# A change to a kernel

A Trainium2 kernel in Tile for eight cores. Each change is traced through the code before it is run; then its result is given, and at the end why.

## The inputs

From the reference program:

~~~python
D_MODEL = 1024
BATCH = 1
SEQ = 128
DEPTH = 1
DEC_BATCH = 1
DEC_SEQ = 1024
PAST_LEN = 128
GRID_W = 64
CHUNK = 128
D_G = 1024
G_HEADS = 8
G_DIM = D_G // G_HEADS
D_RNN = 1024
LRU_HEADS = 16
LRU_DIM = D_RNN // LRU_HEADS
CONV_W = 4
CONV_PAD_L = 2
LRU_C = 8.0
D_FF = 4 * D_MODEL
N_MOD = 6
EPS = 1e-6
SPLITS = [D_G, 2 * D_G, 2 * D_G + D_RNN, 2 * D_G + 2 * D_RNN, 2 * D_G + 2 * D_RNN + D_MODEL]
IN_COLS = 2 * D_G + 2 * D_RNN + 2 * D_MODEL
kernel_name = "hybrid_gmlp_rglru_diffusion_step"
_drawn_inputs = setup_float32
def setup_float32(seed: int = 0) -> dict:
    key = jax.random.key(0)
    ks = jax.random.split(key, 32)
    nrm = lambda k, s, sc: jax.random.normal(k, s, jnp.float32) * sc
    p_lam = jax.random.uniform(ks[20], (DEPTH, 2, D_RNN), jnp.float32, 0.9, 0.999)
    return {
        'x_prompt': nrm(ks[0], (BATCH, SEQ, D_MODEL), 1.0),
        'x_sample': nrm(ks[1], (DEC_BATCH, DEC_SEQ, D_MODEL), 1.0),
        'state_lru': nrm(ks[2], (DEC_BATCH, DEPTH, 2, D_RNN), 0.5),
        'c': nrm(ks[3], (DEC_BATCH, D_MODEL), 1.0),
        'c_ctx': nrm(ks[4], (D_MODEL,), 1.0),
        'w_ada': nrm(ks[5], (DEPTH, D_MODEL, N_MOD * D_MODEL), 0.5 * D_MODEL ** -0.5),
        'b_ada': nrm(ks[6], (DEPTH, N_MOD * D_MODEL), 0.01),
        'g_pre_mix': 1.0 + nrm(ks[7], (DEPTH, D_MODEL), 0.05),
        'g_post_mix': 1.0 + nrm(ks[8], (DEPTH, D_MODEL), 0.05),
        'g_pre_mlp': 1.0 + nrm(ks[9], (DEPTH, D_MODEL), 0.05),
        'g_post_mlp': 1.0 + nrm(ks[10], (DEPTH, D_MODEL), 0.05),
        'w_in': nrm(ks[11], (DEPTH, D_MODEL, IN_COLS), D_MODEL ** -0.5),
        'g_sgu': 1.0 + nrm(ks[12], (DEPTH, D_G), 0.05),
        'w_sp': nrm(ks[13], (DEPTH, G_HEADS, CHUNK, CHUNK), CHUNK ** -0.5),
        'b_sp': 1.0 + nrm(ks[14], (DEPTH, G_HEADS, CHUNK), 0.05),
        'conv_w': nrm(ks[15], (DEPTH, CONV_W, D_RNN), CONV_W ** -0.5),
        'conv_b': nrm(ks[16], (DEPTH, D_RNN), 0.01),
        'w_ra': nrm(ks[17], (DEPTH, 2, LRU_HEADS, LRU_DIM, LRU_DIM), LRU_DIM ** -0.5),
        'b_ra': nrm(ks[18], (DEPTH, 2, D_RNN), 0.1),
        'w_ri': nrm(ks[19], (DEPTH, 2, LRU_HEADS, LRU_DIM, LRU_DIM), LRU_DIM ** -0.5),
        'b_ri': nrm(ks[21], (DEPTH, 2, D_RNN), 0.1),
        'lam': jnp.log(p_lam) - jnp.log1p(-p_lam),
        'w_br_g': nrm(ks[22], (DEPTH, D_G, D_MODEL), D_G ** -0.5),
        'w_br_r': nrm(ks[23], (DEPTH, D_RNN, D_MODEL), D_RNN ** -0.5),
        'w_out': nrm(ks[24], (DEPTH, D_MODEL, D_MODEL), D_MODEL ** -0.5),
        'w_ff1': nrm(ks[25], (DEPTH, D_MODEL, D_FF), D_MODEL ** -0.5),
        'w_ff2': nrm(ks[26], (DEPTH, D_FF, D_MODEL), D_FF ** -0.5),
    }
def setup_float32(seed=0):
    import zlib
    import numpy as np
    out = dict(_drawn_inputs(seed))
    spreads = {}
    factors = {'state_lru': 7.429,
     'g_post_mix': 4.33,
     'g_pre_mlp': 3.628,
     'g_post_mlp': 4.108,
     'g_sgu': 7.947,
     'b_sp': 8.0,
     'b_ra': 2.868}
    for name, (base, spread) in spreads.items():
        noise = np.random.default_rng([zlib.crc32(name.encode()), seed]).standard_normal(out[name].shape)
        drawn = base * np.exp(spread * noise) if base else spread * noise
        out[name] = __import__('jax').numpy.asarray(drawn.astype(out[name].dtype))
    for name, factor in factors.items():
        out[name] = (out[name] * factor).astype(out[name].dtype)
    return out
def setup_inputs():
    return {k: jnp.asarray(v).astype(jnp.bfloat16) for k, v in setup_float32(0).items()}
~~~

## The kernel

This version passes the check below. Parts that the changes do not touch are left out, as marked.

~~~python
from contextlib import ExitStack
from concourse import mybir, bass
from concourse.libnrt import PhysicalAddress, get_dma_mask_from_physical, logical_to_physical_core_id
from concourse.masks import make_identity
BF = mybir.dt.bfloat16
F32 = mybir.dt.float32
AF = mybir.ActivationFunctionType
OP = mybir.AluOpType
ET = mybir.EngineType
AX = ("core_a", "core_b", "hbm")
EPS = 1e-6
def input_shard_spec():
    return {
        "c": (None, AX),
        "c_ctx": (AX,),
        "w_ada": (None, AX, None),
        "state_lru": (None, None, None, AX),
        "g_sgu": (None, AX),
        "w_sp": (None, AX, None, None),
        "b_sp": (None, AX, None),
        "conv_w": (None, None, AX),
        "conv_b": (None, AX),
# ... lines 23 to 30 left out
def kernel(tc, ins, outs):
    nc = tc.nc
    P = 128
    NO = 144
    NH = (64, 80)
    HL = ((0, 64), (64, 144))
    FL = ((0, 88), (88, 144))
    pid = nc.partition_id()
    SYNC = mybir.DependencyInfo(mybir.DependencyClass.Sync, mybir.DependencyReason.DATA)
    xp, xsamp = ins["x_prompt"][0], ins["x_sample"][0]
    out_p, out_s, out_st = outs[0][0], outs[1][0], outs[2][0, 0]
    with ExitStack() as es:
        cst = es.enter_context(tc.sbuf_pool(name="cst", bufs=1))
        big = es.enter_context(tc.sbuf_pool(name="big", bufs=1))
        ps = es.enter_context(tc.psum_pool(name="ps", bufs=1))
        def zbank(dt=F32, name="zb"):
            return ps.tile([P, 512 if dt == F32 else 1024], dt, name=name, tag="z", bufs=6)
        def sbank(shape, dt=F32, name="sbk"):
            return ps.tile(shape, dt, name=name, tag="s", bufs=2)
        sx_all = cst.tile([P, 8, 2], F32, name="sx_all")
        ss_all = cst.tile([P, 8, 9], F32, name="ss_all")
        ag_all = cst.tile([P, 8, 2, NO], BF, name="ag_all")
        yg_all = cst.tile([P, 8, NO], BF, name="yg_all")
        yr_all = cst.tile([P, 8, NO], BF, name="yr_all")
        h2p = [cst.tile([P, 8, n], BF, name=f"h2p{i}") for i, n in enumerate(NH)]
        fr = [cst.tile([P, 8, hi - lo], BF, name=f"fr{i}") for i, (lo, hi) in enumerate(FL)]
        st_all = cst.tile([2, 8, P], BF, name="st_all")
        tok_all = cst.tile([P, 8, 1], F32, name="tok_all")
        wbr2 = [big.tile([P, 8, 1024], BF, name=f"wb{i}") for i in range(2)]
        wbg, wbr = wbr2
        mod1_all = wbr[:, :, 0:64].bitcast(F32)
        mod2_all = wbr[:, :, 64:192].bitcast(F32)
# ... lines 63 to 66 left out
        sems = list(cc.sems)
        es.enter_context(tc.manual_schedule(engines={ET.PE, ET.Activation, ET.DVE, ET.Pool, ET.SP}))
        def allgather(dst, src, sem, pat="R p f -> S p R f"):
            inc = cc.remote_dma_broadcast_einops(dst[:], src[:], remote_sem=sem, repeat=pat)
            cc.wait_inc(sem, inc, acquire=[dst[:]])
        def alltoall(dst, src, sem, pat="R p S f -> S p R f"):
            inc = cc.remote_dma_broadcast_einops(dst[:], src[:], remote_sem=sem, rearrange=pat)
            cc.wait_inc(sem, inc, acquire=[dst[:]])
        def arms():
            for arm in tc.SwitchCoreId([ET.Pool], n=128):
                me = arm.logical % 8
                def target(r):
                    pd = logical_to_physical_core_id(arm.logical - me + r, arm.node_id_4 & 1, trn_type="TRN2")
                    pa = PhysicalAddress.from_phys(pd)
                    return dict(pid=pa.pnc, routing_id=pa.rid, dma_engine_mask=get_dma_mask_from_physical(arm.pa.phys, pd))
                yield me, target
        def to_partner(dst, src, sem):
            for me, target in arms():
                cc.remote_dma(dst[:], src, remote_sem=sem, **target(me ^ 1))
            cc.wait_inc(sem, 16, acquire=[dst[:]])
        chain = []
        def bigload(out, in_, depth=3, after=None):
            d = nc.sync.dma_start(out=out, in_=in_)
            if len(chain) >= depth:
                tc.add_manual_dep(d.ins, chain[-depth].ins.name, SYNC, reason="load depth")
            if after is not None:
                tc.add_manual_dep(d.ins, after.ins.name, SYNC, reason="leave the queues to the exchange")
            chain.append(d)
        U, V, XR, GR, GA, GB = range(6)
        rvc = cst.tile([4, P], BF, name="rvc")
        rvb = cst.tile([56, P], BF, name="rvb")
        rv2 = cst.tile([11, P], BF, name="rv2")
        rv3 = cst.tile([24, P], BF, name="rv3", tag="rvb")
# ... lines 100 to 103 left out
        ada1 = [big.tile([P, 1024], BF, name=f"ada1{m}", tag=f"w{6 + m}") for m in range(2)]
# ... lines 105 to 108 left out
        xt = big.tile([P, 9, 1024], BF, name="xt", tag="xt")
        xo_row = big.tile([P, 1024], BF, name="xo_row", tag="th2")
        nc.sync.dma_start(out=xo_row[:], in_=xsamp[bass.ds(pid * 128, 128), :])
        nc.sync.dma_start(out=xt[:, 8], in_=xp)
        XS = xsamp.rearrange("(i p) d -> p i d", p=P)
        wsrc = ins["w_in"][0].rearrange("(k p) n -> p k n", p=P)
        win = [big.tile([P, 8, P], BF, name=f"win{m}", tag=f"w{m}") for m in range(6)]
        def load_w(m):
            bigload(win[m][:], wsrc[:, :, bass.ds(pid * 128 + m * 1024, 128)])
# ... lines 118 to 123 left out
        xo_rowp = big.tile([16, 1024], BF, name="xo_rowp", tag="th3")
        bigload(xo_rowp[:], xp[bass.ds(pid * 16, 16), :])
        load_w(GA)
        ada2 = big.tile([P, 4096], BF, name="ada2", tag="ada2")
        load_w(U)
        for h in range(2):
            bigload(ada2[:, 2048 * h:2048 * h + 2048], wada[:, 2048 + 2048 * h:4096 + 2048 * h])
        load_w(GB)
        load_w(GR)
        for j, nm in enumerate(("g_post_mix", "g_pre_mlp", "g_post_mlp")):
            nc.sync.dma_start(out=rv3[8 * j:8 * j + 8, :], in_=ins[nm][0].rearrange("(k p) -> k p", p=P))
        def load_br(t, nm):
            src = ins[nm][0].rearrange("(k p) n -> p k n", p=P)
            for h in range(4):
                bigload(t[:, 2 * h:2 * h + 2], src[:, 2 * h:2 * h + 2])
        load_br(wbg, "w_br_g")
        wout = [big.tile([P, 1024], BF, name=f"wout{k}", tag=f"w{k}") for k in (6, 7)]
        ident = cst.tile([P, P], BF, name="ident")
        make_identity(nc, ident[:])
        ones = cst.tile([P, P], BF, name="ones")
        nc.vector.memset(ones[:], 1.0)
        mhalf = cst.tile([P, 16], F32, name="mhalf")
        nc.vector.memset(mhalf[:], -0.5)
        epst = cst.tile([P, 1], F32, name="epst")
        nc.vector.memset(epst[:], EPS)
        wblk = cst.tile([P, 4, P], BF, name="wblk")
        nc.vector.memset(wblk[:], 0.0)
        rowt = cst.tile([P, 256], BF, name="rowt")
        nc.vector.memset(rowt[:], 0.0)
        xrb = big.tile([P, 1158], BF, name="xrb", tag="xrb")
# ... lines 154 to 161 left out
        warm = cst.tile([P, 1], F32, name="warm")
        tpc = sbank([P, 4], BF, "tpc")
        nc.tensor.transpose(tpc[:], rvc[:], ident[0:4, 0:4])
        v4 = cst.tile([P, 4], F32, name="v4")
        nc.vector.tensor_copy(v4[:], tpc[:])
        thc = cst.tile([P, 2], F32, name="thc")
        nc.scalar.activation(thc[:], v4[:, 0:2], AF.Tanh, scale=0.5)
        lam = v4[:, 2:4]
        sp = cst.tile([P, 8], F32, name="sp")
        nc.vector.tensor_scalar(sp[:, 0:2], lam, -1.0, None, OP.mult)
        tch = cst.tile([P, 2], F32, name="tch")
        nc.vector.scalar_tensor_tensor(tch[:], thc[:], 1.0, v4[:, 0:2], OP.add, OP.mult)
        nc.vector.tensor_tensor(sp[:, 2:4], lam, sp[:, 0:2], OP.min)
        scT = cst.tile([P, 2], BF, name="scT")
# ... lines 176 to 180 left out
        v1 = cst.tile([P, 56], F32, name="v1")
        nc.vector.tensor_copy(v1[:], tpb[:])
        cs = cst.tile([P, 2], F32, name="cs")
        ncs = cst.tile([P, 2], F32, name="ncs")
        def modpart(w, n, dst):
            for t in range(n):
                nc.tensor.matmul(dst[:, 2 * t:2 * t + 2], lhsT=w(t), rhs=scT[:], start=True, stop=True, skip_group_check=True)
        pm1 = sbank([P, 32], name="pm1")
        modpart(lambda t: ada1[t // 8][:, 128 * (t % 8):128 * (t % 8) + 128], 16, pm1)
        m1p = cst.tile([P, 32], F32, name="m1p", tag="mp")
        nc.vector.tensor_copy(m1p[:], pm1[:])
        allgather(mod1_all, m1p, sems[0])
        ssx = cst.tile([P, 3], F32, name="ssx")
        rsx = cst.tile([P, 9], F32, name="rsx")
        junk = big.tile([P, 2, 1024], BF, name="junk", tag="L5")
# ... lines 196 to 205 left out
        wsp = cst.tile([P, P], BF, name="wsp", tag="wsp")
# ... lines 207 to 209 left out
        xo = big.tile([P, 8, NO], BF, name="xo")
# ... lines 211 to 222 left out
        v2 = cst.tile([P, 35], F32, name="v2")
# ... lines 224 to 226 left out
        hS = big.tile([P, 8, 1152], BF, name="hS", tag="hS")
        xs = [big.tile([P, 2, 1024], BF, name=f"xs{j}", tag=f"L{j}") for j in range(5)]
        def xst(i):
            return xs[i // 2][:, i % 2]
        def scale_x(i, act=False):
            if act:
                nc.scalar.activation(xst(i), xt[:, i], AF.Copy, scale=rsx[:, i:i + 1])
            else:
                nc.vector.tensor_scalar(xst(i), xt[:, i], rsx[:, i:i + 1], None, OP.mult)
        A1 = cst.tile([P, 8, 2], F32, name="A1")
        m1 = cst.tile([P, 16, 2], F32, name="m1", tag="ms")
        def evict(k, lo, hi, c, src, act):
            if act:
                nc.scalar.activation(hS[:, k, lo:hi], src, AF.Identity, scale=A1[:, k, c:c + 1], bias=m1[:, k, c:c + 1])
            else:
                nc.vector.tensor_scalar(hS[:, k, lo:hi], src, A1[:, k, c:c + 1], m1[:, k, c:c + 1], OP.mult, OP.add)
        def modsum(dst, src, o):
            nc.vector.tensor_reduce(dst.rearrange("p n c -> p (n c)"), src.rearrange("p r n -> p n r"), mybir.AxisListType.X, OP.add)
            nc.vector.tensor_tensor(dst, dst, v1[:, o:o + dst.shape[1]].unsqueeze(2).broadcast_to(list(dst.shape)), OP.add)
# ... lines 246 to 255 left out
        def tr_bank(i0, j):
            tp = zbank(BF)
            tpv = tp[:].rearrange("p (k t) -> p k t", k=2)
            for k in range(2):
                for i in range(4):
                    nc.tensor.transpose(tpv[:, k, 128 * i:128 * i + 128], xst(i0 + i)[:, 128 * (2 * j + k):128 * (2 * j + k) + 128], ident[:])
            return tpv
# ... lines 263 to 274 left out
        PIECES = ((0, 512), (512, 1024), (1024, 1152))
        def zpiece(m, lo, hi):
            zp = zbank()
            for k in range(8):
                nc.tensor.matmul(zp[:, 0:hi - lo], lhsT=win[m][:, k, :], rhs=hS[:, k, lo:hi], start=(k == 0), stop=(k == 7))
            return zp
        W = 1155
        xr_ps = {}
        def xr_mm(j):
            xr_ps[j] = zpiece(XR, *PIECES[j])
        def xr_ev(j):
            lo, hi = PIECES[j]
            off = 2 + lo if lo < 1024 else 1029
            nc.scalar.copy(xrb[:, off:off + hi - lo], xr_ps[j][:, 0:hi - lo])
        gv = big.tile([P, 9, P], BF, name="gv", tag="gv")
        gsq = big.tile([P, 9, P], BF, name="gsq", tag="gsq")
        ssv = cst.tile([P, 9], F32, name="ssv")
        v_ps = {}
        def v_mm(c0, c1):
            zp = zbank()
            for c in range(c0, c1):
                for k in range(8):
                    nc.tensor.matmul(zp[:, 128 * (c - c0):128 * (c - c0) + 128], lhsT=hS[:, k, 128 * c:128 * c + 128],
                                     rhs=win[V][:, k, :], start=(k == 0), stop=(k == 7))
            v_ps[c0] = zp
        def v_ev(c0, c1):
            nc.scalar.activation(gv[:, c0:c1], v_ps[c0][:, 0:128 * (c1 - c0)].rearrange("p (c f) -> p c f", f=P), AF.Gelu_apprx_tanh)
# ... lines 302 to 307 left out
        dg = cst.tile([P, 4, P], BF, name="dg")
        for k in range(4):
            nc.vector.tensor_scalar(dg[:, k], ident[:], convw[:, k:k + 1], None, OP.mult)
        hb = cst.tile([P, 4], F32, name="hb")
# ... lines 312 to 317 left out
        xc = big.tile([P, W], BF, name="xc", tag="xc")
        GP = ((0, 512), (512, 1024), (1024, W))
        def conv(j):
            lo, hi = GP[j]
            zp = zbank()
            for k in range(4):
                nc.tensor.matmul(zp[:, 0:hi - lo], lhsT=dg[:, k], rhs=xrb[:, lo + k:hi + k], start=(k == 0), stop=(k == 3))
            nc.vector.tensor_scalar(xc[:, lo:hi], zp[:, 0:hi - lo], convb, None, OP.add)
        th = [big.tile([P, W], F32, name=f"th{g}", tag=f"L{2 + g}") for g in range(2)]
        th += [big.tile([P, W], BF, name=f"th{g}", tag=f"th{g}") for g in (2, 3)]
        def gate(g, j):
            lo, hi = GP[j]
            gp = zbank()
            nc.tensor.matmul(gp[:, 0:hi - lo], lhsT=wblk[:, g, :], rhs=xc[:, lo:hi], start=True, stop=True)
            nc.scalar.activation(th[g][:, lo:hi], gp[:, 0:hi - lo], AF.Tanh, bias=hb[:, g:g + 1], scale=0.5)
# ... lines 333 to 354 left out
        wspT = cst.tile([P, P], BF, name="wspT")
# ... lines 356 to 358 left out
        gbc = cst.tile([P, P], BF, name="gbc", tag="wsp")
# ... lines 360 to 362 left out
        m2p = cst.tile([P, 64], F32, name="m2p", tag="mp")
# ... lines 364 to 366 left out
        vn = big.tile([P, 9, P], BF, name="vn", tag="vn")
        nc.gpsimd.tensor_tensor(vn[:], gv[:], gbc[:].unsqueeze(1).broadcast_to([P, 9, P]), OP.mult)
        nc.vector.tensor_copy(m2p[:], pm2[:])
        allgather(mod2_all, m2p, sems[3])
        for d in range(2):
            nc.vector.scalar_tensor_tensor(th[2 + d][:], th[2 + d][:], 1.0, xc[:], OP.add, OP.mult)
        av = [big.tile([P, W], F32, name=f"av{d}", tag=f"L{d}") for d in range(2)]
        ty = [big.tile([P, W], F32, name=f"ty{d}", tag=f"L{4 + d}") for d in range(2)]
        ag = big.tile([P, 8, 2, NO], BF, name="ag", tag="ag")
        yg = big.tile([P, 8, NO], BF, name="yg", tag="yg")
        yr = big.tile([P, 8, NO], BF, name="yr", tag="yr")
        gu = big.tile([P, 1152], BF, name="gu", tag="gu")
        ggr = big.tile([P, 1152], BF, name="ggr", tag="ggr")
        def slots(t, lo, hi):
            return t[:, lo // 128:hi // 128, 0:128] if lo < 1024 else t[:, :, 128:144]
        def pview(ap, lo):
            return ap.rearrange("p (s t) -> p s t", t=128 if lo < 1024 else 16)
        for d in range(2):
            nc.scalar.activation(ty[d][:], th[d][:], AF.Tanh, bias=cs[:, d:d + 1], scale=cs[:, d:d + 1])
        for d in range(2):
            nc.scalar.activation(av[d][:], th[d][:], AF.Exp, bias=ncs[:, d:d + 1], scale=ncs[:, d:d + 1])
        def decay(d):
            nc.vector.tensor_tensor(th[d][:], av[d][:], av[d][:], OP.mult)
            nc.vector.scalar_tensor_tensor(ty[d][:], th[d][:], 1.0, ty[d][:], OP.add, OP.mult)
        def raw_z(dst, m, idx):
            lo, hi = PIECES[idx]
            zp = zpiece(m, lo, hi)
            if dst is ag:
                nc.vector.tensor_copy(slots(ag[:, :, 0], lo, hi), pview(zp[:, 0:hi - lo], lo))
            else:
                nc.vector.tensor_copy(dst[:, lo:hi], zp[:, 0:hi - lo])
        raw_z(ag, GA, 0)
        raw_z(ag, GA, 1)
        decay(0)
        raw_z(ag, GA, 2)
        decay(1)
        tpv3 = sbank([P, 24], BF, "tpv3")
        nc.tensor.transpose(tpv3[:], rv3[:], ident[0:24, 0:24])
        nc.vector.tensor_copy(v2[:, 0:24], tpv3[:])
        rv = cst.tile([P, 9], F32, name="rv")
        nc.vector.tensor_reduce(rv[:], ss_all[:].rearrange("p r c -> p c r"), mybir.AxisListType.X, OP.add)
        nc.vector.tensor_scalar(rv[:], rv[:], 1.0 / 1024, EPS, OP.mult, OP.add)
        nc.gpsimd.tensor_tensor(rv[:], rv[:], mhalf[:, 0:9], OP.pow)
        M2 = cst.tile([P, 32, 2], F32, name="M2", tag="ms")
        modsum(M2[:], mod2_all, 16)
        load_br(wbr, "w_br_r")
        coef = cst.tile([P, 4, 8, 2], F32, name="coef")
        def vecb(o):
            return v2[:, o:o + 8].unsqueeze(2).broadcast_to([P, 8, 2])
        nc.vector.scalar_tensor_tensor(coef[:, 0], M2[:, 0:8], 0.5, vecb(0), OP.mult, OP.mult)
        nc.vector.tensor_copy(coef[:, 1], M2[:, 8:16])
        nc.vector.scalar_tensor_tensor(coef[:, 2], M2[:, 16:24], 1.0, vecb(8), OP.add, OP.mult)
        nc.vector.tensor_tensor(coef[:, 3], M2[:, 24:32], vecb(16), OP.mult)
        raw_z(gu, U, 0)
        raw_z(gu, U, 1)
        raw_z(gu, U, 2)
        for c in range(9):
            nc.vector.tensor_scalar(vn[:, c], vn[:, c], rv[:, c:c + 1], None, OP.mult)
        for d in range(2):
            nc.scalar.activation(ty[d][:], ty[d][:], AF.Sqrt, scale=0.25)
        def spatial(idx):
            lo, hi = PIECES[idx]
            c0, c1 = lo // 128, hi // 128
            n = c1 - c0
            zp = zbank()
            nc.tensor.matmul(zp[:, 0:128 * n], lhsT=ones[:], rhs=rowt[:, 0:128].unsqueeze(1).broadcast_to([P, n, P]), start=True, stop=False,
                             skip_group_check=True)
            for c in range(c0, c1):
                nc.tensor.matmul(zp[:, 128 * (c - c0):128 * (c - c0) + 128], lhsT=vn[:, c], rhs=wspT[:], start=False, stop=(c == c1 - 1),
                                 skip_group_check=True)
            return zp
        hv = [big.tile([P, W], BF, name=f"hv{d}", tag=f"L{2 + d}") for d in range(2)]
        def scan(d):
            a, b, h, h0 = av[d], ty[d], hv[d], v2[:, 33 + d:34 + d]
            if d == 0:
                nc.vector.tensor_tensor_scan(h[:, 0:1024], a[:, 0:1024], b[:, 0:1024], h0, OP.mult, OP.add)
                nc.vector.tensor_tensor_scan(h[:, 1027:W], a[:, 1027:W], b[:, 1027:W], 0.0, OP.mult, OP.add)
            else:
                nc.vector.tensor_tensor_scan(h[:, 1023::-1], a[:, 1023::-1], b[:, 1023::-1], h0, OP.mult, OP.add)
                nc.vector.tensor_tensor_scan(h[:, W - 1:1026:-1], a[:, W - 1:1026:-1], b[:, W - 1:1026:-1], 0.0, OP.mult, OP.add)
        def drive(d):
            nc.vector.scalar_tensor_tensor(ty[d][:], ty[d][:], 0.5e-6, th[2 + d][:], OP.max, OP.mult)
        drive(0)
        scan(0)
        nc.scalar.activation(gu[:], gu[:], AF.Gelu_apprx_tanh)
        for idx in range(3):
            lo, hi = PIECES[idx]
            zp = zpiece(GB, lo, hi)
            nc.scalar.activation(slots(ag[:, :, 1], lo, hi), pview(zp[:, 0:hi - lo], lo), AF.Tanh, scale=0.5)
        nc.scalar.activation(ag[:, :, 0], ag[:, :, 0], AF.Tanh, scale=0.5)
        sps = [spatial(idx) for idx in range(3)]
        for idx in range(3):
            lo, hi = PIECES[idx]
            nc.vector.tensor_tensor(slots(yg, lo, hi), pview(gu[:, lo:hi], lo), pview(sps[idx][:, 0:hi - lo], lo), OP.mult)
        drive(1)
        alltoall(yg_all, yg, sems[5])
        alltoall(ag_all, ag, sems[4], "R p S j f -> S p R j f")
        for idx in range(3):
            lo, hi = PIECES[idx]
            zp = zpiece(GR, lo, hi)
            nc.scalar.activation(ggr[:, lo:hi], zp[:, 0:hi - lo], AF.Gelu_apprx_tanh)
        nc.scalar.activation(warm[:], epst[:], AF.Sqrt)
        scan(1)
        st2 = cst.tile([P, 2], BF, name="st2")
        nc.vector.tensor_tensor(hv[0][:, 0:1024], hv[0][:, 0:1024], hv[1][:, 0:1024], OP.add)
        nc.vector.tensor_copy(st2[:, 0:1], hv[0][:, W - 1:W])
        nc.vector.tensor_copy(st2[:, 1:2], hv[1][:, 1027:1028])
        nc.vector.tensor_tensor(hv[0][:, 1027:W], hv[0][:, 1027:W], hv[1][:, 1027:W], OP.add)
        for lo, hi in ((0, 1024), (1024, 1152)):
            o = lo if lo == 0 else 1027
            yr_op = nc.vector.tensor_tensor(slots(yr, lo, hi), pview(hv[0][:, o:o + hi - lo], lo), pview(ggr[:, lo:hi], lo), OP.mult)
        alltoall(yr_all, yr, sems[6])
        worder = (6, 7, XR, V, GA, GB, U, GR)
        wout += [big.tile([P, 1024], BF, name=f"wout{k}", tag=f"w{k}") for k in worder[2:]]
        src = ins["w_out"][0].rearrange("(k p) n -> p k n", p=P)
        ff1 = big.tile([P, 8, 2048], BF, name="ff1")
        ff2 = [big.tile([P, 8, 1024], BF, name=f"ff2{h}", tag=("xt", "hS")[h]) for h in range(2)]
        src1 = ins["w_ff1"][0].rearrange("(k p) n -> p k n", p=P)
        src2 = ins["w_ff2"][0].rearrange("(k p) n -> p k n", p=P)
        for k in range(7):
            bigload(wout[k][:], src[:, k])
        bigload(wout[7][:], src[:, 7], after=yr_op)
        for k in range(8):
            bigload(ff1[:, k], src1[:, k])
        for h in range(8):
            bigload(ff2[h // 4][:, 2 * (h % 4):2 * (h % 4) + 2], src2[:, 2 * h:2 * h + 2])
        cx = [big.tile([P, 8, NO], dt, name=f"cx{q}", tag=tg) for q, (dt, tg) in
              enumerate(((F32, "L4"), (F32, "L5"), (F32, "ag"), (BF, "xc")))]
        for q in (0, 2, 1, 3):
            nc.gpsimd.tensor_copy(cx[q][:, :, 0:128], coef[:, q, :, 0:1].broadcast_to([P, 8, 128]))
            nc.gpsimd.tensor_copy(cx[q][:, :, 128:144], coef[:, q, :, 1:2].broadcast_to([P, 8, 16]))
        def full(dt, name, tag):
            return big.tile([P, 8, NO], dt, name=name, tag=tag)
        TB1, TB2 = full(F32, "tb1", "L0"), full(F32, "tb2", "L1")
        X1, TT = full(F32, "x1", "L2"), full(F32, "t", "L3")
        MGT, SQ = full(BF, "mg", "gu"), full(BF, "sq", "gv")
        H2 = [big.tile([P, 8, n], BF, name=f"h2{i}", tag=("vn", "gsq")[i]) for i, n in enumerate(NH)]
        def stage(lhs, rhs, nk, n, m0, m1):
            zp = zbank()
            for m in range(m0, m1):
                for k in range(nk):
                    nc.tensor.matmul(zp[:, (m - m0) * n:(m - m0 + 1) * n], lhsT=lhs(k, m), rhs=rhs(k), start=(k == 0), stop=(k == nk - 1))
            return zp[:, 0:(m1 - m0) * n].rearrange("p (m t) -> p m t", t=n)
        def cols(w):
            return lambda k, m: w[:, k, 128 * m:128 * m + 128]
        MG = (((0, 8),), ((0, 4), (4, 8)))
        def branch(t, w, src, j, i, g):
            (lo, hi), (m0, m1) = HL[i], MG[i][g]
            zv = stage(cols(w), lambda k: src[:, k, lo:hi], 8, hi - lo, m0, m1)
            nc.vector.scalar_tensor_tensor(t[:, m0:m1, lo:hi], ag_all[:, m0:m1, j, lo:hi], 1.0, zv, OP.add, OP.mult)
        def branch_r(i, g):
            (lo, hi), (m0, m1) = HL[i], MG[i][g]
            branch(TB2, wbr, yr_all, 1, i, g)
            nc.vector.tensor_tensor(MGT[:, m0:m1, lo:hi], TB1[:, m0:m1, lo:hi], TB2[:, m0:m1, lo:hi], OP.add)
        def ssum(lo, hi):
            sps = sbank([P, hi - lo], name="ssps")
            for m in range(8):
                nc.tensor.matmul(sps[:], lhsT=ones[:], rhs=SQ[:, m, lo:hi], start=(m == 0), stop=(m == 7))
            return sps
        def rstd(sps, tag):
            n = sps.shape[1]
            r = cst.tile([P, n], F32, name=f"rst{tag}", tag="rst", bufs=2)
            nc.scalar.activation(r[:], sps[:], AF.Sqrt, scale=1.0 / 1024, bias=epst[:])
            nc.vector.reciprocal(r[:], r[:])
            return r[:].unsqueeze(1).broadcast_to([P, 8, n])
        zo = {}
        def outproj(i, g):
            (lo, hi), (m0, m1) = HL[i], MG[i][g]
            zo[i, g] = stage(lambda k, m: wout[k][:, 128 * m:128 * m + 128], lambda k: MGT[:, worder_k(k), lo:hi], 8, hi - lo, m0, m1)
            nc.scalar.activation(SQ[:, m0:m1, lo:hi], zo[i, g], AF.Square, scale=0.5)
        def out_ev(i, g):
            (lo, hi), (m0, m1) = HL[i], MG[i][g]
            nc.vector.tensor_tensor(TT[:, m0:m1, lo:hi], zo[i, g], cx[0][:, m0:m1, lo:hi], OP.mult)
        def worder_k(k):
            return k
        def mid1(i, sps):
            lo, hi = HL[i]
            r = rstd(sps, f"a{i}")
            nc.vector.tensor_tensor(TT[:, :, lo:hi], TT[:, :, lo:hi], r, OP.mult)
            nc.vector.tensor_tensor(X1[:, :, lo:hi], TT[:, :, lo:hi], xo[:, :, lo:hi], OP.add)
            nc.scalar.activation(SQ[:, :, lo:hi], X1[:, :, lo:hi], AF.Square)
            nc.vector.tensor_tensor(TT[:, :, lo:hi], X1[:, :, lo:hi], cx[2][:, :, lo:hi], OP.mult)
        def mid2(i, sps):
            lo, hi = HL[i]
            r = rstd(sps, f"b{i}")
            nc.vector.tensor_tensor(TT[:, :, lo:hi], TT[:, :, lo:hi], r, OP.mult)
            nc.vector.tensor_tensor(H2[i][:], TT[:, :, lo:hi], cx[1][:, :, lo:hi], OP.add)
            to_partner(h2p[i], H2[i][:], sems[7 + i])
        ft2 = big.tile([P, 2, 16, NO], BF, name="ft2", tag="ada2")
        fto, ftp = ft2[:, 0], ft2[:, 1]
        nrl = [0]
        def ff1_group(ft, src, i, m0, m1):
            lo, hi = HL[i]
            n = hi - lo
            zv = stage(cols(ff1), lambda k: src[:, k], 8, n, m0, m1)
            nrl[0] += 1
            rl = big.tile([P, m1 - m0, n], BF, name=f"rl{n}", tag=("rl", "xrb")[nrl[0] % 2])
            nc.scalar.activation(rl[:], zv, AF.Relu)
            nc.vector.tensor_tensor(ft[:, m0:m1, lo:hi], rl[:], rl[:], OP.mult)
# ... lines 566 to 581 left out
        tok = cst.tile([P, 1], F32, name="tok")
# ... lines 583 to 586 left out
        for m0 in (0, 8):
            ff1_group(fto, H2[0], 0, m0, m0 + 8)
        sB2 = ssum(*HL[1])
        mid2(1, sB2)
        for m0 in (0, 8):
            ff1_group(ftp, h2p[0], 0, m0, m0 + 8)
        for m0 in range(0, 16, 4):
            ff1_group(fto, H2[1], 1, m0, m0 + 4)
        x1b = full(BF, "x1b", "yr")
        nc.gpsimd.tensor_copy(x1b[:], X1[:])
        x1row = big.tile([P, 2, 1024], BF, name="x1row", tag="L1")
        tp = zbank(BF)
        for k in range(8):
            nc.tensor.transpose(tp[0:88, 128 * k:128 * k + 128], x1b[:, k, 0:88], ident[:])
        nc.scalar.copy(x1row[0:88, 0], tp[0:88, :])
        tp = zbank(BF)
        for k in range(8):
            o = 64 * (k // 4)
            nc.tensor.transpose(tp[o:o + 64, 128 * (k % 4):128 * (k % 4) + 128], x1b[:, k, 80:144], ident[:])
        nc.scalar.copy(x1row[:, 1, 0:512], tp[:, 0:512])
        tps = sbank([2, P], BF, name="tps")
        nc.tensor.transpose(tps[:], st2[:], ident[:])
        strow = cst.tile([2, P], BF, name="strow")
        nc.vector.tensor_copy(strow[:], tps[:])
        allgather(st_all, strow, sems[11])
        for m0 in range(0, 16, 4):
            ff1_group(ftp, h2p[1], 1, m0, m0 + 4)
        nc.sync.dma_start(out=out_st.rearrange("s (r p) -> s r p", p=P), in_=st_all[:])
        yrow = [big.tile([88, 1024], BF, name="yrow0", tag="th2"), big.tile([128, 512], BF, name="yrow1", tag="th3")]
        for t in yrow:
            nc.gpsimd.tensor_copy(t[:, 0:8], tok_all[0:t.shape[0], :, 0])
        GB2 = full(BF, "gf", "gu")
        fs = [big.tile([P, 8, hi - lo], BF, name=f"fs{i}", tag=("yg", "vn")[i]) for i, (lo, hi) in enumerate(FL)]
        def ff2_mm(ft, j, m0, m1, extra=None):
            lo, hi = FL[j]
            n = hi - lo
            zp = zbank()
            for m in range(m0, m1):
                o = zp[:, (m - m0) * n:(m - m0 + 1) * n]
                for k in range(16):
                    nc.tensor.matmul(o, lhsT=ff2[k // 8][:, k % 8, 128 * m:128 * m + 128], rhs=ft[:, k, lo:hi],
                                     start=(k == 0), stop=(k == 15 and extra is None))
                if extra is not None:
                    nc.tensor.matmul(o, lhsT=ident[:], rhs=extra[:, m], start=False, stop=True)
            return zp[:, 0:(m1 - m0) * n].rearrange("p (m t) -> p m t", t=n)
        def partner_mm(j, m0, m1):
            nc.scalar.copy(fs[j][:, m0:m1], ff2_mm(ftp, j, m0, m1))
            if m1 == 8:
                to_partner(fr[j], fs[j][:], sems[9 + j])
        def own_mm(j, m0, m1):
            lo, hi = FL[j]
            zv = ff2_mm(fto, j, m0, m1, fr[j])
            nc.scalar.activation(SQ[:, m0:m1, lo:hi], zv, AF.Square)
            nc.vector.tensor_tensor(GB2[:, m0:m1, lo:hi], zv, cx[3][:, m0:m1, lo:hi], OP.mult)
        def own_pe(j, ps2, m0, m1):
            lo, hi = ((0, 88), (80, 144))[j]
            n = hi - lo
            sps, tp = ps2
            for o in ((0,), (0, 64))[j]:
                for m in range(m0, m1):
                    nc.tensor.matmul(sps[o:o + n, :], lhsT=SQ[:, m, lo:hi], rhs=ones[:, 0:1], start=(m == 0), stop=(m == 7),
                                     skip_group_check=True)
            for k in range(m0, m1):
                o, c = (0, k) if j == 0 else (64 * (k // 4), k % 4)
                nc.tensor.transpose(tp[o:o + n, 128 * c:128 * c + 128], GB2[:, k, lo:hi], ident[:])
        def own_rows(j, ps2):
            np_ = (88, 128)[j]
            sps, tp = ps2
            w = (1024, 512)[j]
            r = cst.tile([P, 1], F32, name=f"rr{j}")
            nc.scalar.activation(r[0:np_, :], sps[0:np_, :], AF.Sqrt, scale=1.0 / 1024, bias=epst[0:np_, :])
            nc.vector.reciprocal(r[0:np_, :], r[0:np_, :])
            nc.vector.scalar_tensor_tensor(yrow[j][:], tp[0:np_, 0:w], r[0:np_, :], x1row[0:np_, j, 0:w], OP.mult, OP.add)
            dst = ydst[j]
            for me, target in arms():
                if me:
                    cc.remote_dma(dst[:, me], yrow[j][:], remote_sem=sems[13 + j], **target(0))
                else:
                    inc = sum(target(r)["dma_engine_mask"].bit_count() for r in range(1, 8))
                    cc.wait_inc(sems[13 + j], inc, acquire=[dst])
        ydst = [wbr2[0][0:88], wbr2[1][:, :, 0:512]]
        OS = out_s.rearrange("(r t) d -> t r d", t=128)
        OPR = out_p.rearrange("(r t) d -> t r d", t=16)
        t0 = sbank([P, 1], name="ssr"), None
        partner_mm(0, 0, 4)
        partner_mm(0, 4, 8)
        own_mm(0, 0, 4)
        own_mm(0, 4, 8)
        partner_mm(1, 0, 4)
        t0 = t0[0], zbank(BF)
        own_pe(0, t0, 0, 8)
        partner_mm(1, 4, 8)
        own_rows(0, t0)
        nc.scalar.dma_start(out=OS[0:88, 0], in_=yrow[0][:])
        nc.sync.dma_start(out=OS[0:88, 1:8], in_=ydst[0][:, 1:8])
        t1 = sbank([P, 1], name="ssr1"), zbank(BF)
        own_mm(1, 0, 4)
        own_mm(1, 4, 8)
        own_pe(1, t1, 0, 4)
        own_pe(1, t1, 4, 8)
        own_rows(1, t1)
        for h in range(2):
            c = slice(512 * h, 512 * h + 512)
            (nc.scalar, nc.sync)[h].dma_start(out=OS[88:128, 1:8, c], in_=ydst[1][64 * h + 8:64 * h + 48, 1:8])
            (nc.scalar, nc.sync)[h].dma_start(out=OPR[:, 1:8, c], in_=ydst[1][64 * h + 48:64 * h + 64, 1:8])
            (nc.scalar, nc.sync)[h].dma_start(out=OS[88:128, 0, c], in_=yrow[1][64 * h + 8:64 * h + 48])
            (nc.scalar, nc.sync)[h].dma_start(out=OPR[:, 0, c], in_=yrow[1][64 * h + 48:64 * h + 64])
~~~

## The check

Each version is built for the chip and then run in the instruction-level simulator with its race detector on. The run must end, and the outputs must be finite and agree with the reference within bounds. A version can fail by a data race, a semaphore race, a deadlock, NaN or inf, wrong values, a read of memory that it has not written, or a refusal by the build. The simulator fills memory that was never written with NaN and refuses most reads of bytes that still belong to an earlier tile. Tile gives a tile its slot at its first write; tiles of one tag take their slots in the order in which the code first writes them, while other ready work may be reordered; a deadlock over slots is found when the kernel is built.

## Change 1, to the kernel above

~~~diff
--- before.py
+++ after.py
@@ -34,7 +34,7 @@
     NO = 144
     NH = (64, 80)
     HL = ((0, 64), (64, 144))
-    FL = ((0, 88), (88, 144))
+    FL = ((0, 96), (96, 144))
     pid = nc.partition_id()
     SYNC = mybir.DependencyInfo(mybir.DependencyClass.Sync, mybir.DependencyReason.DATA)
     xp, xsamp = ins["x_prompt"][0], ins["x_sample"][0]
@@ -137,7 +137,6 @@
             for h in range(4):
                 bigload(t[:, 2 * h:2 * h + 2], src[:, 2 * h:2 * h + 2])
         load_br(wbg, "w_br_g")
-        wout = [big.tile([P, 1024], BF, name=f"wout{k}", tag=f"w{k}") for k in (6, 7)]
         ident = cst.tile([P, P], BF, name="ident")
         make_identity(nc, ident[:])
         ones = cst.tile([P, P], BF, name="ones")
@@ -376,7 +375,6 @@
         yg = big.tile([P, 8, NO], BF, name="yg", tag="yg")
         yr = big.tile([P, 8, NO], BF, name="yr", tag="yr")
         gu = big.tile([P, 1152], BF, name="gu", tag="gu")
-        ggr = big.tile([P, 1152], BF, name="ggr", tag="ggr")
         def slots(t, lo, hi):
             return t[:, lo // 128:hi // 128, 0:128] if lo < 1024 else t[:, :, 128:144]
         def pview(ap, lo):
@@ -386,42 +384,50 @@
         for d in range(2):
             nc.scalar.activation(av[d][:], th[d][:], AF.Exp, bias=ncs[:, d:d + 1], scale=ncs[:, d:d + 1])
         def decay(d):
-            nc.vector.tensor_tensor(th[d][:], av[d][:], av[d][:], OP.mult)
+            (nc.vector, nc.gpsimd)[d].tensor_tensor(th[d][:], av[d][:], av[d][:], OP.mult)
             nc.vector.scalar_tensor_tensor(ty[d][:], th[d][:], 1.0, ty[d][:], OP.add, OP.mult)
-        def raw_z(dst, m, idx):
+        for idx in range(3):
             lo, hi = PIECES[idx]
-            zp = zpiece(m, lo, hi)
-            if dst is ag:
-                nc.vector.tensor_copy(slots(ag[:, :, 0], lo, hi), pview(zp[:, 0:hi - lo], lo))
-            else:
-                nc.vector.tensor_copy(dst[:, lo:hi], zp[:, 0:hi - lo])
-        raw_z(ag, GA, 0)
-        raw_z(ag, GA, 1)
-        decay(0)
-        raw_z(ag, GA, 2)
-        decay(1)
-        tpv3 = sbank([P, 24], BF, "tpv3")
-        nc.tensor.transpose(tpv3[:], rv3[:], ident[0:24, 0:24])
-        nc.vector.tensor_copy(v2[:, 0:24], tpv3[:])
+            zp = zpiece(GA, lo, hi)
+            nc.scalar.activation(slots(ag[:, :, 0], lo, hi), pview(zp[:, 0:hi - lo], lo), AF.Tanh, scale=0.5)
+        def raw_u(idx):
+            lo, hi = PIECES[idx]
+            zp = zpiece(U, lo, hi)
+            nc.vector.tensor_copy(gu[:, lo:hi], zp[:, 0:hi - lo])
         rv = cst.tile([P, 9], F32, name="rv")
         nc.vector.tensor_reduce(rv[:], ss_all[:].rearrange("p r c -> p c r"), mybir.AxisListType.X, OP.add)
         nc.vector.tensor_scalar(rv[:], rv[:], 1.0 / 1024, EPS, OP.mult, OP.add)
         nc.gpsimd.tensor_tensor(rv[:], rv[:], mhalf[:, 0:9], OP.pow)
+        decay(0)
+        tpv3 = sbank([P, 24], BF, "tpv3")
+        nc.tensor.transpose(tpv3[:], rv3[:], ident[0:24, 0:24])
+        nc.vector.tensor_scalar(v2[:, 0:8], tpv3[:, 0:8], 0.5, None, OP.mult)
+        nc.vector.tensor_copy(v2[:, 8:24], tpv3[:, 8:24])
+        nc.vector.tensor_scalar(v1[:, 32:40], v1[:, 32:40], 1.0, None, OP.add)
+        raw_u(0)
+        decay(1)
+        raw_u(1)
+        raw_u(2)
+        for c in range(9):
+            nc.vector.tensor_scalar(vn[:, c], vn[:, c], rv[:, c:c + 1], None, OP.mult)
+        M4 = big.tile([P, 4, 64], F32, name="M4", tag="ggr")
         M2 = cst.tile([P, 32, 2], F32, name="M2", tag="ms")
-        modsum(M2[:], mod2_all, 16)
+        nc.gpsimd.tensor_tensor(M4[:], mod2_all[:, 0:4], mod2_all[:, 4:8], OP.add)
+        nc.gpsimd.tensor_tensor(M4[:, 0:2], M4[:, 0:2], M4[:, 2:4], OP.add)
+        nc.gpsimd.tensor_tensor(M4[:, 0], M4[:, 0], M4[:, 1], OP.add)
+        nc.gpsimd.tensor_tensor(M2[:], M4[:, 0].rearrange("p (n c) -> p n c", c=2), v1[:, 16:48].unsqueeze(2).broadcast_to([P, 32, 2]), OP.add)
+        worder = (6, 7, XR, V, GA, GB, U, GR)
+        wout = [big.tile([P, 1024], BF, name=f"wout{k}", tag=f"w{k}") for k in worder[:4]]
+        srco = ins["w_out"][0].rearrange("(k p) n -> p k n", p=P)
+        for k in range(4):
+            bigload(wout[k][:], srco[:, k])
         load_br(wbr, "w_br_r")
-        coef = cst.tile([P, 4, 8, 2], F32, name="coef")
+        coef = cst.tile([P, 3, 8, 2], F32, name="coef")
         def vecb(o):
             return v2[:, o:o + 8].unsqueeze(2).broadcast_to([P, 8, 2])
-        nc.vector.scalar_tensor_tensor(coef[:, 0], M2[:, 0:8], 0.5, vecb(0), OP.mult, OP.mult)
-        nc.vector.tensor_copy(coef[:, 1], M2[:, 8:16])
-        nc.vector.scalar_tensor_tensor(coef[:, 2], M2[:, 16:24], 1.0, vecb(8), OP.add, OP.mult)
-        nc.vector.tensor_tensor(coef[:, 3], M2[:, 24:32], vecb(16), OP.mult)
-        raw_z(gu, U, 0)
-        raw_z(gu, U, 1)
-        raw_z(gu, U, 2)
-        for c in range(9):
-            nc.vector.tensor_scalar(vn[:, c], vn[:, c], rv[:, c:c + 1], None, OP.mult)
+        for q, o, g in ((0, 0, 0), (1, 16, 8), (2, 24, 16)):
+            nc.gpsimd.tensor_tensor(coef[:, q], M2[:, o:o + 8], vecb(g), OP.mult)
+        ggr = big.tile([P, 1152], BF, name="ggr", tag="ggr")
         for d in range(2):
             nc.scalar.activation(ty[d][:], ty[d][:], AF.Sqrt, scale=0.25)
         def spatial(idx):
@@ -453,7 +459,6 @@
             lo, hi = PIECES[idx]
             zp = zpiece(GB, lo, hi)
             nc.scalar.activation(slots(ag[:, :, 1], lo, hi), pview(zp[:, 0:hi - lo], lo), AF.Tanh, scale=0.5)
-        nc.scalar.activation(ag[:, :, 0], ag[:, :, 0], AF.Tanh, scale=0.5)
         sps = [spatial(idx) for idx in range(3)]
         for idx in range(3):
             lo, hi = PIECES[idx]
@@ -476,29 +481,28 @@
             o = lo if lo == 0 else 1027
             yr_op = nc.vector.tensor_tensor(slots(yr, lo, hi), pview(hv[0][:, o:o + hi - lo], lo), pview(ggr[:, lo:hi], lo), OP.mult)
         alltoall(yr_all, yr, sems[6])
-        worder = (6, 7, XR, V, GA, GB, U, GR)
-        wout += [big.tile([P, 1024], BF, name=f"wout{k}", tag=f"w{k}") for k in worder[2:]]
-        src = ins["w_out"][0].rearrange("(k p) n -> p k n", p=P)
+        wout += [big.tile([P, 1024], BF, name=f"wout{k}", tag=f"w{k}") for k in worder[4:]]
         ff1 = big.tile([P, 8, 2048], BF, name="ff1")
         ff2 = [big.tile([P, 8, 1024], BF, name=f"ff2{h}", tag=("xt", "hS")[h]) for h in range(2)]
         src1 = ins["w_ff1"][0].rearrange("(k p) n -> p k n", p=P)
         src2 = ins["w_ff2"][0].rearrange("(k p) n -> p k n", p=P)
-        for k in range(7):
-            bigload(wout[k][:], src[:, k])
-        bigload(wout[7][:], src[:, 7], after=yr_op)
+        for k in range(4, 7):
+            bigload(wout[k][:], srco[:, k])
+        bigload(wout[7][:], srco[:, 7], after=yr_op)
         for k in range(8):
             bigload(ff1[:, k], src1[:, k])
         for h in range(8):
             bigload(ff2[h // 4][:, 2 * (h % 4):2 * (h % 4) + 2], src2[:, 2 * h:2 * h + 2])
         cx = [big.tile([P, 8, NO], dt, name=f"cx{q}", tag=tg) for q, (dt, tg) in
-              enumerate(((F32, "L4"), (F32, "L5"), (F32, "ag"), (BF, "xc")))]
+              enumerate(((BF, "L4"), (BF, "L5"), (BF, "ag"), (BF, "xc")))]
+        csrc = (coef[:, 0], M2[:, 8:16], coef[:, 1], coef[:, 2])
         for q in (0, 2, 1, 3):
-            nc.gpsimd.tensor_copy(cx[q][:, :, 0:128], coef[:, q, :, 0:1].broadcast_to([P, 8, 128]))
-            nc.gpsimd.tensor_copy(cx[q][:, :, 128:144], coef[:, q, :, 1:2].broadcast_to([P, 8, 16]))
+            nc.gpsimd.tensor_copy(cx[q][:, :, 0:128], csrc[q][:, :, 0:1].broadcast_to([P, 8, 128]))
+            nc.gpsimd.tensor_copy(cx[q][:, :, 128:144], csrc[q][:, :, 1:2].broadcast_to([P, 8, 16]))
         def full(dt, name, tag):
             return big.tile([P, 8, NO], dt, name=name, tag=tag)
-        TB1, TB2 = full(F32, "tb1", "L0"), full(F32, "tb2", "L1")
-        X1, TT = full(F32, "x1", "L2"), full(F32, "t", "L3")
+        TB1, TB2 = full(BF, "tb1", "L0"), full(BF, "tb2", "L1")
+        X1, TT = full(BF, "x1", "L2"), full(BF, "t", "L3")
         MGT, SQ = full(BF, "mg", "gu"), full(BF, "sq", "gv")
         H2 = [big.tile([P, 8, n], BF, name=f"h2{i}", tag=("vn", "gsq")[i]) for i, n in enumerate(NH)]
         def stage(lhs, rhs, nk, n, m0, m1):
@@ -525,9 +529,11 @@
             return sps
         def rstd(sps, tag):
             n = sps.shape[1]
-            r = cst.tile([P, n], F32, name=f"rst{tag}", tag="rst", bufs=2)
-            nc.scalar.activation(r[:], sps[:], AF.Sqrt, scale=1.0 / 1024, bias=epst[:])
-            nc.vector.reciprocal(r[:], r[:])
+            sd = cst.tile([P, n], F32, name=f"sd{tag}", tag="sd")
+            r = cst.tile([P, n], BF, name=f"rst{tag}", tag="rst", bufs=2)
+            nc.scalar.activation(sd[:], sps[:], AF.Sqrt, scale=1.0 / 1024, bias=epst[:])
+            with nc.allow_low_precision("row scale, as the activations it scales"):
+                nc.vector.reciprocal(r[:], sd[:])
             return r[:].unsqueeze(1).broadcast_to([P, 8, n])
         zo = {}
         def outproj(i, g):
@@ -592,17 +598,15 @@
             ff1_group(ftp, h2p[0], 0, m0, m0 + 8)
         for m0 in range(0, 16, 4):
             ff1_group(fto, H2[1], 1, m0, m0 + 4)
-        x1b = full(BF, "x1b", "yr")
-        nc.gpsimd.tensor_copy(x1b[:], X1[:])
         x1row = big.tile([P, 2, 1024], BF, name="x1row", tag="L1")
         tp = zbank(BF)
         for k in range(8):
-            nc.tensor.transpose(tp[0:88, 128 * k:128 * k + 128], x1b[:, k, 0:88], ident[:])
-        nc.scalar.copy(x1row[0:88, 0], tp[0:88, :])
+            nc.tensor.transpose(tp[0:96, 128 * k:128 * k + 128], X1[:, k, 0:96], ident[:])
+        nc.scalar.copy(x1row[0:96, 0], tp[0:96, :])
         tp = zbank(BF)
         for k in range(8):
             o = 64 * (k // 4)
-            nc.tensor.transpose(tp[o:o + 64, 128 * (k % 4):128 * (k % 4) + 128], x1b[:, k, 80:144], ident[:])
+            nc.tensor.transpose(tp[o:o + 64, 128 * (k % 4):128 * (k % 4) + 128], X1[:, k, 80:144], ident[:])
         nc.scalar.copy(x1row[:, 1, 0:512], tp[:, 0:512])
         tps = sbank([2, P], BF, name="tps")
         nc.tensor.transpose(tps[:], st2[:], ident[:])
@@ -612,34 +616,36 @@
         for m0 in range(0, 16, 4):
             ff1_group(ftp, h2p[1], 1, m0, m0 + 4)
         nc.sync.dma_start(out=out_st.rearrange("s (r p) -> s r p", p=P), in_=st_all[:])
-        yrow = [big.tile([88, 1024], BF, name="yrow0", tag="th2"), big.tile([128, 512], BF, name="yrow1", tag="th3")]
+        yrow = [big.tile([96, 1024], BF, name="yrow0", tag="th2"), big.tile([128, 512], BF, name="yrow1", tag="th3")]
         for t in yrow:
             nc.gpsimd.tensor_copy(t[:, 0:8], tok_all[0:t.shape[0], :, 0])
         GB2 = full(BF, "gf", "gu")
         fs = [big.tile([P, 8, hi - lo], BF, name=f"fs{i}", tag=("yg", "vn")[i]) for i, (lo, hi) in enumerate(FL)]
-        def ff2_mm(ft, j, m0, m1, extra=None):
+        def ff2_mm(ft, j, m0, m1):
             lo, hi = FL[j]
             n = hi - lo
             zp = zbank()
             for m in range(m0, m1):
-                o = zp[:, (m - m0) * n:(m - m0 + 1) * n]
                 for k in range(16):
-                    nc.tensor.matmul(o, lhsT=ff2[k // 8][:, k % 8, 128 * m:128 * m + 128], rhs=ft[:, k, lo:hi],
-                                     start=(k == 0), stop=(k == 15 and extra is None))
-                if extra is not None:
-                    nc.tensor.matmul(o, lhsT=ident[:], rhs=extra[:, m], start=False, stop=True)
+                    nc.tensor.matmul(zp[:, (m - m0) * n:(m - m0 + 1) * n], lhsT=ff2[k // 8][:, k % 8, 128 * m:128 * m + 128], rhs=ft[:, k, lo:hi],
+                                     start=(m == m0 and k == 0), stop=(k == 15), skip_group_check=True)
             return zp[:, 0:(m1 - m0) * n].rearrange("p (m t) -> p m t", t=n)
-        def partner_mm(j, m0, m1):
+        def partner_mm(j, m0, m1, sem):
             nc.scalar.copy(fs[j][:, m0:m1], ff2_mm(ftp, j, m0, m1))
-            if m1 == 8:
-                to_partner(fr[j], fs[j][:], sems[9 + j])
+            if sem is not None:
+                s0 = 0 if j == 0 else m0
+                to_partner(fr[j][:, s0:m1], fs[j][:, s0:m1], sem)
+        own_z = {}
         def own_mm(j, m0, m1):
+            own_z[j, m0] = ff2_mm(fto, j, m0, m1)
+        def own_ev(j, m0, m1):
             lo, hi = FL[j]
-            zv = ff2_mm(fto, j, m0, m1, fr[j])
+            zv = own_z[j, m0]
+            nc.tensor.matmul(zv, lhsT=ident[:], rhs=fr[j][:, m0:m1], start=False, stop=True, skip_group_check=True)
             nc.scalar.activation(SQ[:, m0:m1, lo:hi], zv, AF.Square)
             nc.vector.tensor_tensor(GB2[:, m0:m1, lo:hi], zv, cx[3][:, m0:m1, lo:hi], OP.mult)
         def own_pe(j, ps2, m0, m1):
-            lo, hi = ((0, 88), (80, 144))[j]
+            lo, hi = (FL[0], (80, 144))[j]
             n = hi - lo
             sps, tp = ps2
             for o in ((0,), (0, 64))[j]:
@@ -650,9 +656,9 @@
                 o, c = (0, k) if j == 0 else (64 * (k // 4), k % 4)
                 nc.tensor.transpose(tp[o:o + n, 128 * c:128 * c + 128], GB2[:, k, lo:hi], ident[:])
         def own_rows(j, ps2):
-            np_ = (88, 128)[j]
             sps, tp = ps2
             w = (1024, 512)[j]
+            np_ = (96, 128)[j]
             r = cst.tile([P, 1], F32, name=f"rr{j}")
             nc.scalar.activation(r[0:np_, :], sps[0:np_, :], AF.Sqrt, scale=1.0 / 1024, bias=epst[0:np_, :])
             nc.vector.reciprocal(r[0:np_, :], r[0:np_, :])
@@ -664,30 +670,36 @@
                 else:
                     inc = sum(target(r)["dma_engine_mask"].bit_count() for r in range(1, 8))
                     cc.wait_inc(sems[13 + j], inc, acquire=[dst])
-        ydst = [wbr2[0][0:88], wbr2[1][:, :, 0:512]]
+        ydst = [wbr2[0][0:96], wbr2[1][:, :, 0:512]]
         OS = out_s.rearrange("(r t) d -> t r d", t=128)
         OPR = out_p.rearrange("(r t) d -> t r d", t=16)
         t0 = sbank([P, 1], name="ssr"), None
-        partner_mm(0, 0, 4)
-        partner_mm(0, 4, 8)
+        partner_mm(0, 0, 4, None)
+        partner_mm(0, 4, 8, sems[9])
         own_mm(0, 0, 4)
         own_mm(0, 4, 8)
-        partner_mm(1, 0, 4)
+        own_ev(0, 0, 4)
+        own_ev(0, 4, 8)
+        partner_mm(1, 0, 4, sems[10])
         t0 = t0[0], zbank(BF)
         own_pe(0, t0, 0, 8)
-        partner_mm(1, 4, 8)
         own_rows(0, t0)
-        nc.scalar.dma_start(out=OS[0:88, 0], in_=yrow[0][:])
-        nc.sync.dma_start(out=OS[0:88, 1:8], in_=ydst[0][:, 1:8])
+        nc.scalar.dma_start(out=OS[0:96, 0], in_=yrow[0][:])
+        partner_mm(1, 4, 8, sems[15])
+        nc.sync.dma_start(out=OS[0:96, 1:8], in_=ydst[0][:, 1:8])
         t1 = sbank([P, 1], name="ssr1"), zbank(BF)
         own_mm(1, 0, 4)
+        own_ev(1, 0, 4)
         own_mm(1, 4, 8)
+        own_ev(1, 4, 8)
         own_pe(1, t1, 0, 4)
         own_pe(1, t1, 4, 8)
         own_rows(1, t1)
-        for h in range(2):
-            c = slice(512 * h, 512 * h + 512)
-            (nc.scalar, nc.sync)[h].dma_start(out=OS[88:128, 1:8, c], in_=ydst[1][64 * h + 8:64 * h + 48, 1:8])
-            (nc.scalar, nc.sync)[h].dma_start(out=OPR[:, 1:8, c], in_=ydst[1][64 * h + 48:64 * h + 64, 1:8])
-            (nc.scalar, nc.sync)[h].dma_start(out=OS[88:128, 0, c], in_=yrow[1][64 * h + 8:64 * h + 48])
-            (nc.scalar, nc.sync)[h].dma_start(out=OPR[:, 0, c], in_=yrow[1][64 * h + 48:64 * h + 64])
+        for own in (True, False):
+            for h in range(2):
+                c, o = slice(512 * h, 512 * h + 512), 64 * h
+                eng = (nc.scalar, nc.sync)[h]
+                r = 0 if own else slice(1, 8)
+                src = yrow[1] if own else ydst[1][:, 1:8]
+                eng.dma_start(out=OS[96:128, r, c], in_=src[o + 16:o + 48])
+                eng.dma_start(out=OPR[:, r, c], in_=src[o + 48:o + 64])
~~~

### Trace

1. The hunks, in order.
 - `FL` becomes (0,96),(96,144), which resizes `fr`, `fs`, the ff2 pieces and output rows.
 - `wout` and `ggr` are declared later. A new `M4` joins tag "ggr".
 - `decay(1)` squares on Pool. GA goes from PSUM to `ag` through ACT Tanh, and the late Tanh over `ag` goes.
 - `rv` moves up. `v2[:,0:8]` is halved and `v1[:,32:40]` gets +1. `M2` and `coef` are built on Pool, with `coef` at three planes.
 - Four `wout` loads move ahead of `load_br(wbr)`.
 - `cx`, `TB1`, `TB2`, `X1`, `TT` and the row scale become bf16. A tile `sd` is new and `x1b` is gone.
 - `ff2_mm` starts once per bank, and `own_ev` adds `fr` later.
 - `fr[1]` travels in two halves on `sems[10]` and `sems[15]`.
 - The tail order and the output DMAs change.

2. Coefficient algebra. `mod2_all` is 64 F32 values per rank (128 bf16 columns), 8 ranks. The tree sums 0:4 with 4:8, then 2 with 2, then 1 with 1, so `M4[:,0]` holds all 8 ranks. Its layout is 2t+c, as `modpart` writes `dst[:, 2*t:2*t+2]`, which matches "(n c)". `M2` row 16 takes `v1[32]`, so the +1 on `v1[:,32:40]` lands on M2 rows 16:24, replacing the former `1.0, OP.add`. The old 0.5 sits in `v2[:,0:8]`. `coef` 0,1,2 come from M2 rows 0, 16, 24 with vectors 0, 8, 16, and `csrc` maps them to cx 0, 2, 3, with `M2[:, 8:16]` for cx 1. The values agree.

3. Does `M4` collide with `ggr`? Tag "ggr" has one slot. `M4` is 1024 bytes and `ggr` 2304. `M4` is first written before `ggr`, and its last read is the `M2` add, which depends on nothing of `ggr`. No slot cycle. `M2` now lives until the `cx` copies; no later printed tile takes tag "ms".

4. Can `load_br(wbr, ...)` overwrite the gathered modulation? `mod2_all` is a view of `wbr`. Both halves are read by the first `M4` addition, which precedes the load in code, and the overlap is tracked on the same tile. Closed.

5. Early weight loads. `worder[:4]` is 6, 7, XR, V, so tags w6, w7, w2, w1. Their holders are `ada1` (read by `modpart(...,16,pm1)`) and `win[2]`, `win[1]`, read through `xr_mm` and `v_mm`. The calls of those helpers are in left-out lines; the printed consumers `xc` and `vn` need them earlier. The remaining tags w4, w5, w0, w3 are first written after the GA, GB, U, GR matmuls in the code, as `wout[4:]`. `src` is replaced by `srco` in all w_out loads.

6. Pool work. `th[1] = av[1]*av[1]` and the M/coef operations have SBUF operands only, so the ban on PSUM for GpSimd does not bite. The PSUM source `tpv3` is read by DVE. `decay(1)`'s DVE half waits for Pool, and Pool's `rv` power waits for an earlier DVE operation; both dependencies point back in the code. Successive `M4` instructions stay on their own partitions, so no Q7 core reads another's share.

7. `ag`. `slots(ag[:, :, 0], ...)` gives [128,4,128] twice and [128,8,16], as `pview` does. Tanh with scale 0.5 now occurs once, straight from PSUM, and the removed whole-plane Tanh would have been the second. `alltoall(ag_all, ag, ...)` still follows all six writes.

8. bf16 changes. `X1` is bf16, so transposing it into `tp` (bf16) matches dtypes. `rstd` writes F32 `sd`, then a bf16 reciprocal inside `allow_low_precision`. `sd` has one slot: the next Sqrt waits for the previous reciprocal, which stands earlier. Its growth, at most 320 bytes, is met by `rst` shrinking by 2 bytes per element in two buffers. Is the accuracy lost? `X1` was already rounded to bf16 for the output rows. New roundings are a few relative steps of about 2^-9 on TT, cx and the scale; the sums for the norms stay in F32 PSUM. No large cancellation appears in the printed path. The bounds are not given, so a small doubt remains.

9. PSUM accumulation in `ff2_mm`. Piece 0 has n = 96: m = 0 writes columns 0:96, m = 1 96:192, m = 3 288:384, 1536 bytes of a 2048-byte bank. Only m0,k=0 has start. Do the other columns add stale data? The Trainium skill's PSUM page states that such a first matmul clears the written bits over the whole bank on the quadrants written; M is 128, so all four. The first matmul of m = 1 finds its bits clear and overwrites; k = 1..15 add. In `own_ev`, `ident` times `fr[j][:, m0:m1]` is [128,4,96], 384 columns, with all bits set, so it adds. A start per m would have wiped earlier columns' bits before that add; the single start keeps them. Piece 1 has n = 48, 192 columns, same result.

10. Banks. Tag "z" takes partner, partner, own, own, partner, t0: six. The seventh, partner(1,4), reuses the first, free after its `fs` copy. `own_z` of half 0 is finished before the half-1 own banks need slots. No cycle.

11. Exchange. `partner_mm(0,0,4,None)` sends nothing; the second call sends 0:8 on `sems[9]`. Half 1 sends 0:4 on `sems[10]` and 4:8 on `sems[15]`, each waited for once at 16, with acquire on exactly its slice. `own_ev(1,4,8)` reads 4:8 after the second wait. The sends read `fs` slices that ACT has already written; later writes are to other bytes. `fr` has private storage, so an early arrival hits nobody. The creation of `cc.sems` is left out; 13 and 14 are in use and no printed line uses 15.

12. Cross-core hang? Core 0 waits on `sems[13]` for the other seven rows before its 4:8 send. Core 1 sends its row 0 after its `sems[10]` wait, which core 0 has served, and before waiting on `sems[15]`. The row needs only half 0 of `fr`. No circle.

13. Rows. `own_pe(0)` transposes 96 columns into `tp[0:96]`; `own_rows` reads 96 of `tp`, `sps` and `x1row`, all written. Half 1 covers 80:144: columns 80:96 of SQ and GB2 come from half 0, the rest from half 1. Row 96 is partition 16, so o+16:o+48 gives 32 rows to OS[96:128], and o+48:o+64 gives 16 prompt rows. `ydst[0]` and `yrow[0]` both have 96 partitions. Slices for `own` are [32,512], for the rest [32,7,512]. Shapes fit.

14. No fault follows. The riskiest new access is the delayed `fr` add in `own_ev`, closed by `start=(m == m0 and k == 0)`. Residual doubts are bf16 accuracy and the left-out semaphore count. The forecast is a pass.

Verdict before the run: it passes the check (chance of passing: 82 in 100).

### Result

The version passed the check.

## Why change 1 passed

A near version failed with a semaphore race:

~~~text
concourse.bass_interp.WorkerRaceCondition: Worker process crashed during simulation: 1 (exit code 1), 7 (exit code 1), 8 (exit code 1)
Worker 1 raised bass_rust.SemaphoreRace: core 1 (I-2552) increments semaphore 110:collective_9_88 from 16 to 32 and is ordered neither after PE (I-2806)'s wait for it >= 16 nor after core 1 (I-2356) (incremented it to 16), which that wait counted: on hardware it may land first and be what that wait saw instead.
(The other workers' errors are in this exception's `raised`, and on stderr.)
~~~

From that version to this one (the hunks that bear on the fault; 5 others are left out):

~~~diff
--- before.py
+++ after.py
@@ -630,9 +629,11 @@
                 for k in range(16):
                     nc.tensor.matmul(zp[:, (m - m0) * n:(m - m0 + 1) * n], lhsT=ff2[k // 8][:, k % 8, 128 * m:128 * m + 128], rhs=ft[:, k, lo:hi],
-                                     start=(k == 0), stop=(k == 15), skip_group_check=True)
+                                     start=(m == m0 and k == 0), stop=(k == 15), skip_group_check=True)
             return zp[:, 0:(m1 - m0) * n].rearrange("p (m t) -> p m t", t=n)
         def partner_mm(j, m0, m1, sem):
             nc.scalar.copy(fs[j][:, m0:m1], ff2_mm(ftp, j, m0, m1))
-            to_partner(fr[j][:, m0:m1], fs[j][:, m0:m1], sem)
+            if sem is not None:
+                s0 = 0 if j == 0 else m0
+                to_partner(fr[j][:, s0:m1], fs[j][:, s0:m1], sem)
         own_z = {}
         def own_mm(j, m0, m1):
@@ -670,9 +671,9 @@
                     inc = sum(target(r)["dma_engine_mask"].bit_count() for r in range(1, 8))
                     cc.wait_inc(sems[13 + j], inc, acquire=[dst])
-        ydst = [wbr2[0][0:96], wbr2[1][0:112, :, 0:512]]
+        ydst = [wbr2[0][0:96], wbr2[1][:, :, 0:512]]
         OS = out_s.rearrange("(r t) d -> t r d", t=128)
         OPR = out_p.rearrange("(r t) d -> t r d", t=16)
         t0 = sbank([P, 1], name="ssr"), None
-        partner_mm(0, 0, 4, sems[9])
+        partner_mm(0, 0, 4, None)
         partner_mm(0, 4, 8, sems[9])
         own_mm(0, 0, 4)
~~~

The easiest place to break was the exchange of `fr[0]`. In the near version `partner_mm(0, 0, 4, sems[9])` and `partner_mm(0, 4, 8, sems[9])` each sent a half on one semaphore, and each send brings 16. The fold for columns 0:4, `own_ev(0, 0, 4)`, waits for 16. Nothing orders the two sends, so the second half's 16 could have been the 16 that the wait saw.

The message says this: `collective_9_88` goes "from 16 to 32", ordered neither after PE's wait for >= 16 nor after the increment that the wait counted. That PE I-2806 is the first `fr` add is likely; the message gives only ids. The rule comes from the message. The Trainium skill's DMA page states the same hazard for two DMAs in flight on one semaphore.

The passing version sends `fr[0]` once: `partner_mm(0, 0, 4, None)`, then `s0 = 0 if j == 0 else m0` with `sems[9]`. Half 1 has `sems[10]` and `sems[15]`, one send each.

The near version also had `start=(k == 0)` per m. By the PSUM page the later starts clear the earlier columns' bits, so the delayed add would overwrite their sums. The run does not show it, since it ended at the race. `start=(m == m0 and k == 0)` avoids it.

On a chip. No chip run of this version is shown, and a pass in the simulator leaves that open.

The trace in hindsight. The forecast was right. Step 11 decided it: one send per semaphore, each "waited for once at 16". Step 9 closed the delayed add.

Step 12 is false twice. "Core 0 waits on `sems[13]` for the other seven rows before its 4:8 send": `cc.wait_inc` holds no engine, and later accesses of `ydst[0]`, here the sync DMA, wait. "after its `sems[10]` wait": the row-0 send hangs on `own_ev(0, ...)` and so on `sems[9]`; `sems[10]` guards `fr[1]`, which `own_rows(0, t0)` does not read. The conclusion of no circle stands. Step 8's list of new roundings is too short: `TB1` and `TB2` are now bf16 as well, and `X1` is rounded before its norm and the feed-forward path too, no longer only for the output rows.

The result settles step 8's accuracy doubt and step 11's doubt about `sems[15]`, both in the simulator only. Step 5 leans on left-out calls of `xr_mm` and `v_mm`.

To carry over. When a transfer is split into pieces whose readers start early, count the sends on each semaphore: two unordered sends of 16 let a wait for 16 be met by the wrong piece, so give each piece its own semaphore, or use one joint send, or let every reader wait for the sum of the increments, or use a later send whose increment is ordered after the wait or after the increments that the wait counted.
